# A change to a kernel

A Trainium2 kernel in raw Bass. Each change is traced through the code before it is run; then its result is given, and at the end why.

## The inputs

From the reference program:

~~~python
D_MODEL = 1024
BATCH = 1
SEQ = 512
DEPTH = 2
GRID_W = 64
Q_BLOCK = 128
ROPE_THETA = 10000.0
EPS = 1e-6
N_HEADS_A = 8
N_KV_A = 2
GROUP_A = N_HEADS_A // N_KV_A
HEAD_DIM_A = 64
WIDTH_A = N_HEADS_A * HEAD_DIM_A
N_HEADS_B = 8
Q_LORA = 384
KV_LORA = 256
QK_NOPE = 64
QK_ROPE = 32
V_DIM_B = 64
WIDTH_B = N_HEADS_B * V_DIM_B
IN_SIZES = (WIDTH_A, N_KV_A * HEAD_DIM_A, N_KV_A * HEAD_DIM_A, Q_LORA, KV_LORA, QK_ROPE, D_MODEL, D_MODEL)
IN_COLS = sum(IN_SIZES)
N_MOD = 6
N_EXPERTS = 16
N_GROUPS = 4
EXPERTS_PER_GROUP = N_EXPERTS // N_GROUPS
TOP_K = 2
D_EXPERT = 512
MOE_BLOCK = 128
kernel_name = "hybrid_gqa_mla_grouped_moe_encoder"
_drawn_inputs = setup_inputs
def setup_inputs(seed: int = 0) -> dict:
    key = jax.random.key(seed)
    ks = jax.random.split(key, 22)
    f32 = jnp.float32
    nrm = lambda k, shape, s: jax.random.normal(k, shape, f32) * s
    gain = lambda k, shape: 1.0 + 0.01 * jax.random.normal(k, shape, f32)
    return {
        "x": nrm(ks[0], (BATCH, SEQ, D_MODEL), 1.0),
        "c": nrm(ks[1], (BATCH, D_MODEL), 1.0),
        "w_ada": nrm(ks[2], (DEPTH, D_MODEL, N_MOD * D_MODEL), 0.5 * D_MODEL ** -0.5),
        "b_ada": nrm(ks[3], (DEPTH, N_MOD * D_MODEL), 0.01),
        "norm1": gain(ks[4], (DEPTH, D_MODEL)),
        "w_in": nrm(ks[5], (DEPTH, D_MODEL, IN_COLS), D_MODEL ** -0.5),
        "q_norm_a": gain(ks[6], (DEPTH, HEAD_DIM_A)),
        "k_norm_a": gain(ks[7], (DEPTH, HEAD_DIM_A)),
        "q_a_norm": gain(ks[8], (DEPTH, Q_LORA)),
        "kv_norm": gain(ks[9], (DEPTH, KV_LORA)),
        "w_q_b": nrm(ks[10], (DEPTH, Q_LORA, N_HEADS_B * (QK_NOPE + QK_ROPE)), Q_LORA ** -0.5),
        "w_kv_b": nrm(ks[11], (DEPTH, KV_LORA, N_HEADS_B * (QK_NOPE + V_DIM_B)), KV_LORA ** -0.5),
        "w_proj_a": nrm(ks[12], (DEPTH, WIDTH_A, D_MODEL), WIDTH_A ** -0.5),
        "w_proj_b": nrm(ks[13], (DEPTH, WIDTH_B, D_MODEL), WIDTH_B ** -0.5),
        "w_o": nrm(ks[14], (DEPTH, D_MODEL, D_MODEL), D_MODEL ** -0.5),
        "norm2": gain(ks[15], (DEPTH, D_MODEL)),
        "w_router": nrm(ks[16], (D_MODEL, N_EXPERTS), D_MODEL ** -0.5),
        "router_bias": nrm(ks[17], (N_EXPERTS,), 0.01),
        "w1": nrm(ks[18], (DEPTH, N_EXPERTS, D_MODEL, D_EXPERT), D_MODEL ** -0.5),
        "w3": nrm(ks[19], (DEPTH, N_EXPERTS, D_MODEL, D_EXPERT), D_MODEL ** -0.5),
        "w2": nrm(ks[20], (DEPTH, N_EXPERTS, D_EXPERT, D_MODEL), D_EXPERT ** -0.5),
        "norm_f": gain(ks[21], (D_MODEL,)),
    }
def setup_inputs(seed=0):
    import zlib
    import numpy as np
    out = dict(_drawn_inputs(seed))
    spreads = {}
    factors = {'norm1': 5.885,
     'q_norm_a': 8.0,
     'k_norm_a': 8.0,
     'q_a_norm': 8.0,
     'kv_norm': 8.0,
     'norm_f': 5.486}
    for name, (base, spread) in spreads.items():
        noise = np.random.default_rng([zlib.crc32(name.encode()), seed]).standard_normal(out[name].shape)
        drawn = base * np.exp(spread * noise) if base else spread * noise
        out[name] = __import__('jax').numpy.asarray(drawn.astype(out[name].dtype))
    for name, factor in factors.items():
        out[name] = (out[name] * factor).astype(out[name].dtype)
    return out
~~~

## The kernel

This version passes the check below. Parts that the changes do not touch are left out, as marked.

~~~python
from contextlib import ExitStack
import numpy as np
import concourse.bass as bass
from concourse import mybir
P = 128
D = 1024
SEQ = 512
NT = SEQ // P
NC = D // P
DEPTH = 2
NMOD = 6
GRID_W = 64
THETA = 10000.0
EPS = 1e-6
HD = 64
# ... lines 16 to 20 left out
Z_ITEMS = ((0, 512), (512, 256), (768, 384), (1152, 288))
Z_V, Z_QL, Z_KVL, Z_KR = 640, 768, 1152, 1408
E = 16
EG = 4
F = 512
# ... lines 26 to 52 stand in the diff
    c[:, C_UT:C_UT + P] = np.triu(np.ones((P, P), np.float32), 1)
    pos = np.arange(SEQ)
    row, col = (pos // GRID_W).astype(np.float32), (pos % GRID_W).astype(np.float32)
# ... lines 56 to 59 left out
        for at, f in ((cc, np.cos), (cs, np.sin)):
# ... lines 61 to 64 left out
    token = np.arange(NT)[None, :] * P + np.arange(P)[:, None]
    c[:, C_TK:C_TK + NT] = token
# ... lines 67 to 72 stand in the diff
    f32, i32 = mybir.dt.float32, mybir.dt.int32
    ALU = mybir.AluOpType
    ACT = mybir.ActivationFunctionType
    X = mybir.AxisListType.X
    b_ada_v = b_ada.rearrange("l (g q n) -> l g q n", q=4, n=512)
    mod_d = nc.dram_tensor("mod_d", [DEPTH, NMOD * D], f32, kind="Internal").ap()
    xn_d = nc.dram_tensor("xn_d", [SEQ, D], f32, kind="Internal").ap()
    ys_d = nc.dram_tensor("ys_d", [SEQ * 2, D], f32, kind="Internal").ap()
# ... lines 81 to 89 left out
    w1_v = w1.rearrange("l e (p c) f -> (l e) p c f", c=NC)
    w3_v = w3.rearrange("l e (p c) f -> (l e) p c f", c=NC)
    w2_v = w2.rearrange("l e (c p) n -> (l e) p c n", p=P)
    with ExitStack() as ctx:
        def sb(name, shape, dt=f32):
            return ctx.enter_context(nc.sbuf_tensor(name, shape, dt))
        def sem(name):
            return ctx.enter_context(nc.semaphore(name))
        ring = sb("ring", [P, R, 4096])
        x = sb("x", [P, NT, D])
        hT = sb("hT", [P, NC, SEQ])
        reg_a = sb("reg_a", [P, 4096])
# ... lines 102 to 105 left out
        reg_f = sb("reg_f", [P, 2048])
        cst = sb("cst", [P, C_N])
# ... lines 108 to 121 left out
        lsum = sb("lsum", [P, 4])
        linv = sb("linv", [P, 4])
# ... lines 124 to 135 stand in the diff
        sin_a = cst[:, C_SA:C_SA + 128].rearrange("p (t n) -> p t n", t=NT)
        cos_b = cst[:, C_CB:C_CB + 64].rearrange("p (t n) -> p t n", t=NT)
# ... lines 138 to 145 left out
        xg = reg_b[:, 0:2048].rearrange("p (b n) -> p b n", b=2)
        xsT = reg_b[:, 2048:4096].rearrange("p (b c n) -> p b c n", b=2, c=NC)
        u_s = reg_b[:, 4096:4608]
        sg_e = reg_b[:, 4608:5120]
        uT = reg_b[:, 5120:5632].rearrange("p (c n) -> p c n", c=4)
# ... lines 151 to 159 left out
        ysb = reg_d[:, 0:2048].rearrange("p (b n) -> p b n", b=2)
# ... lines 161 to 173 left out
        def rt(k):
            return reg_f[:, k * 64:(k + 1) * 64].rearrange("p (t e) -> p t e", t=NT)
# ... lines 176 to 184 stand in the diff
            return cur[:, 0, c:c + 1]
        def scale2(c):
            return cur[:, 3, c:c + 1]
# ... lines 188 to 193 stand in the diff
        def heads_kv(k):
            return ring[:, k % R, 3 * 384:3 * 384 + 2 * 512].rearrange("p (a n) -> p a n", a=2)
        bank = [ctx.enter_context(nc.psum_tensor(f"bank{k}", [P, 512], f32)) for k in range(8)]
# ... lines 197 to 218 left out
        cur2_s = sem("scale2_ready")
# ... lines 220 to 226 stand in the diff
        wm_s = sem("root_table_loaded")
# ... lines 228 to 230 left out
        tr_r = sem("transposes_ready")
# ... lines 232 to 258 left out
        xn_st = sem("normed_stored")
        lg_r = sem("logits_ready")
        sc_s = sem("router_scores")
        oh_s = sem("one_hots")
        rk_r = sem("ranks_ready")
# ... lines 264 to 271 stand in the diff
        u_s_s = sem("expert_hidden")
        y_r, y_e = sem("expert_out_ready"), sem("expert_out_read")
        ys_st = [sem(f"expert_out_stored{k}") for k in range(2)]
# ... lines 275 to 277 left out
        ov_sl = sem("extra_slots_of_tokens")
        ov_tp = sem("extra_table_psum_ready")
        ov_tb = sem("extra_table_ready")
# ... lines 281 to 295 left out
        def wait(eng, s, value):
            eng.wait_ge(s, value)
            eng.sem_inc(ticks, 1)
        def after(l):
# ... lines 300 to 307 stand in the diff
                    with eng.Fori(0, E) as e:
                        n = eng.value_load(cnt_i[0:1, bass.ds(e, 1)], min_val=0, max_val=SEQ)
# ... lines 310 to 313 left out
        def _(sp):
            sp.dma_start(cond[:, 0, :], c_in[0].rearrange("(p c) -> p c", c=NC)).then_inc(cond_in, 16)
            for r in range(ADA_PRE):
                sp.dma_start(slot(r, 2, AW), ada_v[0, 0][:, 2 * r:2 * r + 2, :]).then_inc(w_rdy[r], 16)
# ... lines 318 to 323 left out
            def load(k, dst_shape, src):
                a, n = dst_shape
                sp.dma_start(slot(k % R, a, n), src).then_inc(w_rdy[k % R], 16)
# ... lines 327 to 333 left out
            with sp.Fori(0, DEPTH) as l:
# ... lines 335 to 377 left out
                load(21, (4, 512), pb_v[l, :, :, 512:D])
# ... lines 379 to 433 stand in the diff
            for t in range(NT):
# ... lines 435 to 438 left out
        def _(pool):
            pool.dma_start(cst[:, :], consts).then_inc(c_in_s, 16)
# ... lines 441 to 450 left out
            with pool.Fori(0, DEPTH) as l:
# ... lines 452 to 458 left out
                for g in range(2):
                    if g == 0:
                        wait(pool, tr_r, l * TR + (TR_LAT + 5))
# ... lines 462 to 465 left out
                pool.dma_start(cur[:, 2:4, :], mod_d[l, 3 * D:5 * D].rearrange("(m p c) -> p m c", m=2, c=NC)).then_inc(cur2_ld, 16)
                wait(pool, o_e, l * UNITS + UNITS)
                pool.dma_start(g1_row, mod_d[l, 2 * D:3 * D].partition_broadcast(P)).then_inc(row_ld, 16)
                pool.dma_start(g2_row, mod_d[l, 5 * D:6 * D].partition_broadcast(P)).then_inc(row_ld, 16)
                pool.dma_start(nf_row, norm_f.partition_broadcast(P)).then_inc(row_ld, 16)
                for t in range(NT):
# ... lines 472 to 511 stand in the diff
                    pool.tensor_copy(idy[:, 0:1], table[:, bass.ds(e + E, 1)]).then_inc(ov_i, 1)
# ... lines 513 to 518 left out
                    wait(pool, ov_st, n * 16 + 16)
# ... lines 520 to 527 stand in the diff
        def _(act):
# ... lines 529 to 561 left out
            with act.Fori(0, DEPTH) as l:
# ... lines 563 to 666 left out
                act.wait_ge(lg_r, l + 1)
                A(reg_f[:, 0:64], bank[2][:, 0:64], ACT.Sigmoid).then_inc(sc_s, 1)
                def tokens_out(g, b, p0):
                    for k in range(2):
                        act.wait_ge(tr_r, g + (k + 1))
                        for c in range(4):
                            cc = 4 * k + c
# ... lines 674 to 681 stand in the diff
                    gu = g if last else g + 2
# ... lines 683 to 696 stand in the diff
                        for c in range(4):
# ... lines 698 to 701 left out
                    act.wait_ge(ov_h, n * 2 + 1)
# ... lines 703 to 709 stand in the diff
                act.wait_ge(x2, DEPTH * NT + t + 1)
# ... lines 711 to 713 left out
        def _(v):
            TT, TS, STT = v.tensor_tensor, v.tensor_scalar, v.scalar_tensor_tensor
# ... lines 716 to 723 left out
# ... lines 724 to 729 stand in the diff
            def mean_square(base, t):
                v.wait_ge(sq_s, base * NT + (t + 1))
                TS(ssq[:, t:t + 1], ssq[:, t:t + 1], 1.0 / D, EPS, ALU.mult, ALU.add).then_inc(ms_s, 1)
            def scaled(base, t):
# ... lines 734 to 736 left out
                return TS(xn[:, t, :], x[:, t, :], rstd[:, t:t + 1], None, ALU.mult).then_inc(xn_s, 1)
            def combine(layer, t):
# ... lines 739 to 741 left out
                STT(x[:, t, :], cy[t][:, 1, :], gw[:, 1, t:t + 1], x[:, t, :], ALU.mult, ALU.add).then_inc(x2, 1)
# ... lines 743 to 751 left out
            with v.Fori(0, DEPTH) as l:
# ... lines 753 to 934 left out
                with v.If(l < DEPTH - 1):
                    v.wait_ge(nb_s, l * 16 + 16)
# ... lines 937 to 966 stand in the diff
                    v.drain()
                    v.wait_ge(h3_r, at + 1)
# ... lines 969 to 990 stand in the diff
# ... lines 991 to 993 left out
                    for h in range(2):
                        v.wait_ge(ov_y, n * 2 + (h + 1))
                        cols = slice(h * 512, (h + 1) * 512)
# ... lines 997 to 1010 stand in the diff
                    combine(DEPTH - 1, t)
                if t:
# ... lines 1013 to 1017 left out
                    STT(xn[:, u, :], x[:, u, :], rstd[:, u:u + 1], nf_row, ALU.mult, ALU.mult).then_inc(out_s, 1)
        @block.tensor
        def _(pe):
# ... lines 1021 to 1045 left out
            with pe.Fori(0, DEPTH) as l:
# ... lines 1047 to 1213 left out
                logits(NT - 1).then_inc(lg_r, 1)
# ... lines 1215 to 1222 left out
                pe.wait_ge(oh_s, l + 1)
# ... lines 1224 to 1236 stand in the diff
                        pe.wait_ge(tr_e, g + (k - 1))
                        for c in range(4):
                            ins = pe.transpose(bank[(p0 + k) % 2][:, c * P:(c + 1) * P], xv[:, 4 * k + c, :], ident)
                        ins.then_inc(tr_r, 1)
                def up(tokens, w1s, w3s, s1, s3):
                    for s, bk, done in ((w1s, 4, s1), (w3s, 5, s3)):
# ... lines 1243 to 1245 left out
                        ins.then_inc(done, 1)
                def down(s, done):
                    w = slot(s, 4, D)
                    for n in range(2):
                        for c in range(4):
                            ins = pe.matmul(bank[6 + n][:, :], uT[:, c, :], w[:, c, n * 512:(n + 1) * 512],
                                            start=c == 0, stop=c == 3)
                        ins.then_inc(done, 1)
                def hidden_transposes(b):
# ... lines 1255 to 1309 stand in the diff
                    xv = xg[:, 0, :].rearrange("p (q c) -> p c q", c=NC)
# ... lines 1311 to 1315 left out
                    up(xsT[:, 0, :, :], 3, 4, ov_h, ov_h)
                    pe.wait_ge(ov_u, n + 1)
# ... lines 1318 to 1328 stand in the diff
    from concourse.bass_utils import run_bass_kernel_spmd
# ... lines 1330 to 1340 left out
~~~

## The check

Each version is built for the chip and then run in the instruction-level simulator with its race detector on. The run must end, and the outputs must be finite and agree with the reference within bounds. A version can fail by a data race, a semaphore race, a deadlock, NaN or inf, wrong values, a read of memory that it has not written, or a refusal by the build. The simulator fills memory that was never written with NaN and refuses most reads of bytes that still belong to an earlier tile.

## Change 1, to the kernel above

~~~diff
--- before.py
+++ after.py
@@ -26,27 +26,56 @@
 BIG = 3.0e38
 R = 6
 NONE = 2 * SEQ
-MIX_ITEMS = 24
-ITEMS = MIX_ITEMS + 3 * E
+ITEMS = 24
 LOADS = [2 if k in (8, 11, 16, 20) else 1 for k in range(ITEMS)]
 ADA_A, ADA_B = (4, 5, 6, 7), (9, 10, 12, 13)
 ADA_ITEM = ADA_A + ADA_B
 ADA_PRE = 4
 NX = 2 * D // P
 ADA_IN = 8
-TR = 90
+TR = 78
 UNITS = 32
+PASSES = 12
+EXPERT_RANK = (None, None, 9, 10, 0, 1, 2, 11, 12, 5, 6, 7, 8, 3, 4, 13)
+TILES = (((0, 0, 128),), ((1, 0, 128),), ((2, 0, 64), (3, 64, 64)), ((4, 0, 128),), ((5, 0, 128),), ((6, 0, 128),),
+         ((7, 0, 64), (8, 64, 64)), ((9, 0, 32), (9, 32, 32), (9, 64, 32), (10, 96, 32)), ((10, 0, 64), (11, 64, 64)),
+         ((11, 0, 32), (12, 32, 32), (12, 64, 32), (12, 96, 32)), ((13, 0, 128),),
+         ((14, 0, 32), (14, 32, 32), (14, 64, 32), (15, 96, 32)))
+RANKED = E - 2
+def rows_by_rank():
+    first, rows = [None] * RANKED, [0] * RANKED
+    for p, tiles in enumerate(TILES):
+        for j, at, n in tiles:
+            r = EXPERT_RANK[j]
+            if r is not None:
+                first[r] = p * P + at if first[r] is None else first[r]
+                rows[r] += n
+    return first, rows
+MOE_LOADS = ((0, 0, 0), (0, 1, 1), (1, 0, 2), (1, 1, 3), (0, 2, 4), (1, 2, 5),
+             (2, 0, 6), (3, 0, 7), (2, 1, 0), (3, 1, 1), (4, 0, 2), (4, 1, 3), (2, 2, 4), (3, 2, 6),
+             (5, 0, 7), (5, 1, 0), (4, 2, 1), (6, 0, 5), (6, 1, 2), (5, 2, 3),
+             (7, 0, 4), (8, 0, 6), (7, 1, 7), (8, 1, 0), (6, 2, 1),
+             (9, 0, 5), (10, 0, 2), (9, 1, 3), (10, 1, 4), (7, 2, 6), (8, 2, 0),
+             (11, 0, 7), (11, 1, 1), (9, 2, 5), (10, 2, 3), (12, 0, 0), (12, 1, 6), (11, 2, 2),
+             (13, 0, 4), (13, 1, 5), (12, 2, 7),
+             (14, 0, 0), (15, 0, 1), (14, 1, 6), (15, 1, 3), (13, 2, 4), (14, 2, 5), (15, 2, 7))
+MOE_SLOT = {(j, m): s for j, m, s in MOE_LOADS}
 TR_N1, TR_QK, TR_LAT, TR_N2, TR_X0 = 0, 8, 13, 34, 42
 TR_MLA = (18, 26)
 AW = 2048
 C_ID, C_UT, C_CA, C_SA, C_CB, C_SB, C_GW, C_EW, C_TK, C_RW, C_IO = 0, 128, 256, 384, 512, 576, 640, 644, 660, 664, 672
-C_N = 800
+C_TR, C_KE, C_P0, C_BC = 800, 816, 832, 848
+C_N = 876
 GQA_PAIRS = [(j, t) for j in range(4) for t in range(NT)]
 def slot_loads(k):
     return sum(LOADS[j] for j in range(k % R, k + 1, R))
 PRE = [1 if s < ADA_PRE else 0 for s in range(R)]
 def slot_total(s):
-    return sum(LOADS[s::R])
+    return (sum(LOADS[s::R]) if s < R else 0) + sum(1 for load in MOE_LOADS if load[2] == s)
+def moe_loads(j, m):
+    s = MOE_SLOT[j, m]
+    n = [load for load in MOE_LOADS if load[2] == s].index((j, m, s)) + 1
+    return n + (PRE[s] + sum(LOADS[s::R]) if s < R else 0)
 def constants():
     c = np.zeros((P, C_N), np.float32)
     c[:, C_ID:C_ID + P] = np.eye(P, dtype=np.float32)
@@ -67,6 +96,14 @@
     for k in range(2):
         c[:, C_RW + k * NT:C_RW + (k + 1) * NT] = 2 * token + k - NONE
     c[:, C_IO:C_IO + P] = np.arange(P)
+    for k in range(2):
+        c[:, C_TR + k * 8:C_TR + (k + 1) * 8:2] = token
+        c[:, C_TR + k * 8 + 1:C_TR + (k + 1) * 8:2] = 2 * token + k - NONE
+    c[:, C_KE:C_KE + E] = E - 1 - np.arange(E)
+    c[:, C_P0:C_P0 + PASSES + 1] = P * np.arange(PASSES + 1)
+    first, rows = rows_by_rank()
+    c[:, C_BC:C_BC + RANKED] = first
+    c[:, C_BC + RANKED:C_BC + 2 * RANKED] = rows
     return c
 def trunk(nc, x_in, c_in, w_ada, b_ada, norm1, w_in, q_norm_a, k_norm_a, q_a_norm, kv_norm, w_q_b,
           w_kv_b, w_proj_a, w_proj_b, w_o, norm2, w_router, router_bias, w1, w3, w2, norm_f, consts, out):
@@ -124,12 +161,14 @@
         cur = sb("cur", [P, 4, NC])
         gain1, gain2 = sb("gain1", [P, NC]), sb("gain2", [P, NC])
         flag_i = sb("flag_i", [1, 1], i32)
+        order_i = sb("order_i", [1, RANKED], i32)
+        lim = sb("lim", [P, 2, E])
         cond = sb("cond", [P, 2, NC])
         gw = sb("gw", [P, 2, NT])
         table = sb("table", [P, 2 * E], i32)
         cnt_i = sb("cnt_i", [P, E], i32)
-        idx = sb("idx", [P, 2], i32)
-        idy = sb("idy", [P, 2], i32)
+        idx = sb("idx", [P, 1], i32)
+        idy = sb("idy", [P, 1], i32)
         ident = cst[:, C_ID:C_ID + P]
         utri = cst[:, C_UT:C_UT + P]
         cos_a = cst[:, C_CA:C_CA + 128].rearrange("p (t n) -> p t n", t=NT)
@@ -176,9 +215,19 @@
         score, biased, oh1, oh2, r_a, r_b = (rt(k) for k in range(6))
         r_s = reg_f[:, 448:640]
         upto = r_s[:, 64:128].rearrange("p (t e) -> p t e", t=NT)
-        rank_k = reg_f[:, 736:744].rearrange("p (k t) -> p k t", k=2)
-        chosen = reg_f[:, 768:1024].rearrange("p (k t n) -> p k t n", k=2, t=NT)
+        oh12 = reg_f[:, 128:256].rearrange("p (k n) -> p k n", k=2)
+        oh_x = reg_f[:, 0:128].rearrange("p (k n) -> p k n", k=2)
+        row_k = reg_f[:, 744:752]
+        pass_k = reg_f[:, 752:760]
+        chosen = reg_f[:, 768:960].rearrange("p (q w n) -> p q w n", q=2 * NT, w=2)
+        chosen_x = reg_f[:, 768:1024].rearrange("p (k t n) -> p k t n", k=2, t=NT)
         slot_of = reg_f[:, 1024:2048].rearrange("p (q n) -> p q n", n=P)
+        def rr(k):
+            return reg_f[:, 1024 + k * 196:1024 + (k + 1) * 196].rearrange("p (e r) -> p e r", e=RANKED)
+        more, rank_oh, order_p = rr(0), rr(1), rr(2)
+        lim_p = reg_f[:, 1024 + 3 * 196:1024 + 5 * 196].rearrange("p (m e r) -> p m e r", m=2, e=RANKED)
+        beyond = reg_f[:, 1024:1024 + 8 * (PASSES + 1)].rearrange("p (q n) -> p q n", n=PASSES + 1)
+        in_pass = reg_f[:, 1152:1152 + 8 * PASSES].rearrange("p (q n) -> p q n", n=PASSES)
         def scale1(c):
             return cur[:, 1, c:c + 1]
         def shift1(c):
@@ -188,6 +237,10 @@
         def shift2(c):
             return cur[:, 2, c:c + 1]
         def slot(s, a, n):
+            if s == R:
+                return hT[:, :, :].rearrange("p c n -> p (c n)")[:, 0:a * n].rearrange("p (a n) -> p a n", a=a)
+            if s == R + 1:
+                return reg_a[:, 0:a * n].rearrange("p (a n) -> p a n", a=a)
             return ring[:, s, 0:a * n].rearrange("p (a n) -> p a n", a=a)
         def heads_q(k):
             return ring[:, k % R, 0:3 * 384].rearrange("p (a n) -> p a n", a=3)
@@ -220,7 +273,7 @@
         mod_st = sem("mod_stored")
         col_r = sem("mod_columns_ready")
         cur_s = sem("layer_mod_ready")
-        w_rdy = [sem(f"slot{k}_loaded") for k in range(R)]
+        w_rdy = [sem(f"slot{k}_loaded") for k in range(R + 2)]
         x2 = sem("x_after_moe")
         x1 = sem("x_after_mixer")
         sq_s = sem("square_sums")
@@ -264,8 +317,8 @@
         ds_s = sem("counts_and_slots")
         tp_r = sem("slot_table_psum_ready")
         tb_s = sem("slot_table_ready")
-        ix_s = sem("gather_index_ready")
-        iy_s = sem("scatter_index_ready")
+        ord_s = sem("expert_order_ready")
+        fl_s = sem("counts_beyond_rows_ready")
         xg_s = [sem(f"tokens_gathered{k}") for k in range(2)]
         h1_r, h3_r = sem("h1_ready"), sem("h3_ready")
         sge_s = sem("h1_sigmoid")
@@ -300,8 +353,8 @@
             return nc.s_assert_within(l + 1, 1, DEPTH - 1, skip_runtime_bounds_check_because="inside If(l < DEPTH - 1)")
         def extra_blocks(eng, blocks, tables, body, new_table=None):
             most = eng.value_load(flag_i[0:1, 0:1], min_val=0, max_val=SEQ)
-            with eng.If(most > P):
-                with eng.Fori(1, eng.snap((most + (P - 1)) >> 7)) as b:
+            with eng.If(most > 0):
+                with eng.Fori(0, eng.snap((most + (P - 1)) >> 7)) as b:
                     if new_table is not None:
                         new_table(eng.snap(blocks), eng.snap(tables))
                     eng.reg_add(tables, tables, 1)
@@ -379,55 +432,127 @@
                 for n, s in ((0, ya_r), (1, yb_r)):
                     wait(sp, s, l * 8 + 4)
                     load(22 + n, (NC, 512), wo_v[l, :, :, n * 512:(n + 1) * 512])
+                def load_w1(j, e):
+                    s = MOE_SLOT[j, 0]
+                    sp.dma_start(slot(s, NC, F), w1_v[l * E + e]).then_inc(w_rdy[s], 16)
+                def load_w3(j, e):
+                    s = MOE_SLOT[j, 1]
+                    sp.dma_start(slot(s, NC, F), w3_v[l * E + e]).then_inc(w_rdy[s], 16)
+                def load_w2(j, e):
+                    s = MOE_SLOT[j, 2]
+                    sp.dma_start(slot(s, 4, D), w2_v[l * E + e]).then_inc(w_rdy[s], 16)
                 wait(sp, ga_r, l * 8 + 8)
-                load(24, (NC, F), w1_v[l * E])
+                load_w1(0, 0)
                 wait(sp, gb_r, l * 8 + 8)
-                load(25, (NC, F), w3_v[l * E])
+                load_w3(0, 0)
                 wait(sp, ya_r, l * 8 + 8)
-                load(26, (NC, F), w1_v[l * E + 1])
+                load_w1(1, 1)
                 wait(sp, yb_r, l * 8 + 8)
-                load(27, (NC, F), w3_v[l * E + 1])
+                load_w3(1, 1)
                 wait(sp, wo_r, l * 8 + 8)
-                load(28, (4, D), w2_v[l * E])
-                load(29, (NC, F), w1_v[l * E + 2])
-                wait(sp, h1_r, l * E + 1)
-                load(30, (NC, F), w3_v[l * E + 2])
-                wait(sp, h3_r, l * E + 1)
-                load(31, (4, D), w2_v[l * E + 1])
-                with sp.Fori(0, 6) as i:
-                    e0 = l * E + 2 * i
-                    for r in range(2):
-                        k = 32 + 3 * r
-                        wait(sp, h1_r, e0 + (r + 2))
-                        load(k, (NC, F), w1_v[e0 + (r + 3)])
-                        wait(sp, h3_r, e0 + (r + 2))
-                        load(k + 1, (NC, F), w3_v[e0 + (r + 3)])
-                        wait(sp, y_r, (e0 + (r + 1)) * 2)
-                        load(k + 2, (4, D), w2_v[e0 + (r + 2)])
-                wait(sp, h1_r, l * E + 14)
-                load(68, (NC, F), w1_v[l * E + 15])
-                wait(sp, h3_r, l * E + 14)
-                load(69, (NC, F), w3_v[l * E + 15])
-                wait(sp, y_r, l * 2 * E + 26)
-                load(70, (4, D), w2_v[l * E + 14])
-                wait(sp, h1_r, l * E + 15)
-                load(71, (4, D), w2_v[l * E + 15])
-                wait(sp, h3_r, l * E + 15)
-                wait(sp, y_r, l * 2 * E + 28)
-                wait(sp, h1_r, l * E + 16)
+                load_w2(0, 0)
+                load_w2(1, 1)
+                wait(sp, ord_s, l + 1)
+                rank = [None if r is None else sp.value_load(order_i[0:1, r:r + 1], min_val=0, max_val=E - 1) for r in EXPERT_RANK]
+                wait(sp, lg_r, l + 1)
+                load_w1(2, rank[2])
+                wait(sp, xn_st, l * 64 + 64)
+                load_w1(3, rank[3])
+                wait(sp, h1_r, l * PASSES + 1)
+                load_w3(2, rank[2])
+                wait(sp, h3_r, l * PASSES + 1)
+                load_w3(3, rank[3])
+                wait(sp, h1_r, l * PASSES + 2)
+                load_w1(4, rank[4])
+                wait(sp, h3_r, l * PASSES + 2)
+                load_w3(4, rank[4])
+                wait(sp, y_r, (l * PASSES + 1) * 2)
+                load_w2(2, rank[2])
+                wait(sp, h1_r, l * PASSES + 3)
+                load_w2(3, rank[3])
+                wait(sp, h1_r, l * PASSES + 3)
+                load_w1(5, rank[5])
+                wait(sp, h3_r, l * PASSES + 3)
+                load_w3(5, rank[5])
+                wait(sp, h3_r, l * PASSES + 3)
+                load_w2(4, rank[4])
+                wait(sp, y_r, (l * PASSES + 2) * 2)
+                load_w1(6, rank[6])
+                wait(sp, h1_r, l * PASSES + 4)
+                load_w3(6, rank[6])
+                wait(sp, h3_r, l * PASSES + 4)
+                load_w2(5, rank[5])
+                wait(sp, y_r, (l * PASSES + 3) * 2)
+                load_w1(7, rank[7])
+                wait(sp, y_r, (l * PASSES + 3) * 2)
+                load_w1(8, rank[8])
+                wait(sp, h1_r, l * PASSES + 5)
+                load_w3(7, rank[7])
+                wait(sp, h3_r, l * PASSES + 5)
+                load_w3(8, rank[8])
+                wait(sp, y_r, (l * PASSES + 4) * 2)
+                load_w2(6, rank[6])
+                wait(sp, h1_r, l * PASSES + 6)
+                load_w1(9, rank[9])
+                wait(sp, h3_r, l * PASSES + 6)
+                load_w1(10, rank[10])
+                wait(sp, y_r, (l * PASSES + 5) * 2)
+                load_w3(9, rank[9])
+                wait(sp, h1_r, l * PASSES + 7)
+                load_w3(10, rank[10])
+                wait(sp, h1_r, l * PASSES + 7)
+                load_w2(7, rank[7])
+                wait(sp, h3_r, l * PASSES + 7)
+                load_w2(8, rank[8])
+                wait(sp, h3_r, l * PASSES + 7)
+                load_w1(11, rank[11])
+                wait(sp, y_r, (l * PASSES + 6) * 2)
+                load_w3(11, rank[11])
+                wait(sp, h1_r, l * PASSES + 8)
+                load_w2(9, rank[9])
+                wait(sp, h3_r, l * PASSES + 8)
+                load_w2(10, rank[10])
+                wait(sp, y_r, (l * PASSES + 7) * 2)
+                load_w1(12, rank[12])
+                wait(sp, y_r, (l * PASSES + 7) * 2)
+                load_w3(12, rank[12])
+                wait(sp, h1_r, l * PASSES + 9)
+                load_w2(11, rank[11])
+                wait(sp, h3_r, l * PASSES + 9)
+                load_w1(13, rank[13])
+                wait(sp, y_r, (l * PASSES + 8) * 2)
+                load_w3(13, rank[13])
+                wait(sp, h1_r, l * PASSES + 10)
+                load_w2(12, rank[12])
+                wait(sp, h1_r, l * PASSES + 10)
+                load_w1(14, rank[14])
+                wait(sp, h3_r, l * PASSES + 10)
+                load_w1(15, rank[15])
+                wait(sp, h3_r, l * PASSES + 10)
+                load_w3(14, rank[14])
+                wait(sp, y_r, (l * PASSES + 9) * 2)
+                load_w3(15, rank[15])
+                wait(sp, h1_r, l * PASSES + 11)
+                load_w2(13, rank[13])
+                wait(sp, h3_r, l * PASSES + 11)
+                load_w2(14, rank[14])
+                wait(sp, y_r, (l * PASSES + 10) * 2)
+                load_w2(15, rank[15])
+                wait(sp, h1_r, l * PASSES + PASSES)
+                wait(sp, y_r, (l * PASSES + 10) * 2)
                 with sp.If(l < DEPTH - 1):
                     for i in range(3):
                         load_z(after(l), i)
-                wait(sp, y_r, l * 2 * E + 2 * E)
+                wait(sp, y_r, (l * PASSES + PASSES) * 2)
                 def body(e, n):
                     wait(sp, ov_free, n + 1)
                     sp.dma_start(slot(3, NC, F), w1_v[l * E + e]).then_inc(ov_w, 16)
                     sp.dma_start(slot(4, NC, F), w3_v[l * E + e]).then_inc(ov_w, 16)
                     sp.dma_start(slot(5, 4, D), w2_v[l * E + e]).then_inc(ov_w, 16)
-                wait(sp, ds_s, l + 1)
+                wait(sp, fl_s, l + 1)
                 extra_blocks(sp, n_ov, n_tab, body)
                 for b in range(2):
-                    wait(sp, ys_st[b], l * 128 + 128)
+                    wait(sp, ys_st[b], l * 96 + 96)
                 wait(sp, ov_all, l + 1)
                 for t in range(NT):
                     sp.dma_start(cy[t].rearrange("p k n -> p (k n)"), ys_d.rearrange("(t p k) n -> t p (k n)", p=P, k=2)[t]).then_inc(cg_s[t], 16)
@@ -472,40 +597,25 @@
                     wait(pool, xn_s, l * 2 * NT + NT + t + 1)
                     pool.dma_start(xn_d[t * P:(t + 1) * P, :], xn[:, t, :]).then_inc(xn_st, 16)
                 wait(pool, xn_st, l * 64 + 64)
-                def gather(e, b, n_wait):
-                    if n_wait is not None:
-                        wait(pool, tr_r, n_wait)
-                    if isinstance(e, int):
-                        tokens = table[:, e:e + 1]
-                    else:
-                        tokens = idx[:, b:b + 1]
-                        pool.tensor_copy(tokens, table[:, bass.ds(e, 1)]).then_inc(ix_s, 1)
-                        wait(pool, ix_s, l * 12 + (e - 2))
-                    pool.indirect_dma_start(xg[:, b, :], None, xn_d, bass.IndirectOffsetOnAxis(tokens, 0),
+                def gather(p):
+                    b = p % 2
+                    if p >= 2:
+                        wait(pool, tr_r, l * TR + (TR_X0 + 2 if p == 2 else TR_X0 + 3 * (p - 2) + 1))
+                    pool.indirect_dma_start(xg[:, b, :], None, xn_d, bass.IndirectOffsetOnAxis(table[:, p:p + 1], 0),
                                             bounds_check=SEQ - 1, oob_is_err=False).then_inc(xg_s[b], 16)
-                def scatter(e, b):
-                    wait(pool, y_e, (l * E + e) * 2 + 2)
-                    if isinstance(e, int):
-                        rows = table[:, E + e:E + e + 1]
-                    else:
-                        rows = idy[:, b:b + 1]
-                        pool.tensor_copy(rows, table[:, bass.ds(e + E, 1)]).then_inc(iy_s, 1)
-                        wait(pool, iy_s, l * 12 + (e + 1))
-                    pool.indirect_dma_start(ys_d, bass.IndirectOffsetOnAxis(rows, 0), ysb[:, b, :], None,
+                def scatter(p):
+                    b = p % 2
+                    wait(pool, y_e, (l * PASSES + p) * 2 + 2)
+                    pool.indirect_dma_start(ys_d, bass.IndirectOffsetOnAxis(table[:, PASSES + p:PASSES + p + 1], 0), ysb[:, b, :], None,
                                             bounds_check=2 * SEQ - 1, oob_is_err=False).then_inc(ys_st[b], 16)
                 wait(pool, tb_s, l + 1)
                 wait(pool, x1, l * 8 + 8)
-                gather(0, 0, None)
-                gather(1, 1, None)
-                gather(2, 0, l * TR + (TR_X0 + 2))
-                with pool.Fori(0, 6) as i:
-                    for r in range(2):
-                        f = 2 * i + r
-                        gather(f + 3, (3 + r) % 2, l * TR + (TR_X0 + 4) + f * 3)
-                        scatter(f, r)
-                gather(15, 1, l * TR + (TR_X0 + 4 + 12 * 3))
-                for f in range(12, E):
-                    scatter(f, f % 2)
+                for p in range(3):
+                    gather(p)
+                for p in range(PASSES):
+                    if p + 3 < PASSES:
+                        gather(p + 3)
+                    scatter(p)
                 def body(e, n):
                     wait(pool, ov_free, n + 1)
                     pool.tensor_copy(idx[:, 0:1], table[:, bass.ds(e, 1)]).then_inc(ov_i, 1)
@@ -520,8 +630,9 @@
                     pool.sem_inc(ov_free, 1)
                 def new_table(n, m):
                     for b in range(2):
-                        wait(pool, ys_st[b], l * 128 + 128)
+                        wait(pool, ys_st[b], l * 96 + 96)
                     wait(pool, ov_tb, m + 1)
+                wait(pool, fl_s, l + 1)
                 extra_blocks(pool, n_ov, n_tab, body, new_table)
                 pool.sem_inc(ov_all, 1)
         @block.scalar
@@ -674,8 +785,8 @@
                             ins = A(xsT[:, b, cc, :], bank[(p0 + k) % 2][:, c * P:(c + 1) * P], ACT.Identity,
                                     scale=scale2(cc), bias=shift2(cc))
                         ins.then_inc(tr_e, 1)
-                def expert(e, p, g, first=False, last=False):
-                    act.wait_ge(h1_r, l * E + e + 1)
+                def expert(e, p, g, last=False):
+                    act.wait_ge(h1_r, l * PASSES + e + 1)
                     A(sg_e, bank[4][:, :], ACT.Sigmoid).then_inc(sge_s, 1)
                     if not last:
                         tokens_out(g, 1 - p, p)
@@ -683,14 +794,8 @@
                     act.wait_ge(tr_r, gu + 1)
                     A(uT[:, :, :], bank[(p if not last else 1)][:, :], ACT.Copy).then_inc(tr_e, 1)
                 tokens_out(l * TR + TR_X0, 0, 0)
-                expert(0, 0, l * TR + TR_X0 + 2, first=True)
-                for e in (1, 2):
-                    expert(e, e % 2, l * TR + (TR_X0 + 2 + 3 * e))
-                with act.Fori(0, 6) as i:
-                    for r in range(2):
-                        e = 2 * i + (3 + r)
-                        expert(e, (3 + r) % 2, l * TR + (TR_X0 + 2 + 9 + 3 * r) + i * 6)
-                expert(15, 1, l * TR + (TR_X0 + 2 + 45), last=True)
+                for e in range(PASSES):
+                    expert(e, e % 2, l * TR + (TR_X0 + 2 + 3 * e), last=e == PASSES - 1)
                 def body(e, n):
                     for k in range(2):
                         act.wait_ge(ov_t, n * 3 + (k + 1))
@@ -703,7 +808,7 @@
                     A(sg_e, bank[4][:, :], ACT.Sigmoid).then_inc(ov_g, 1)
                     act.wait_ge(ov_t, n * 3 + 3)
                     A(uT[:, :, :], bank[0][:, :], ACT.Copy).then_inc(ov_te, 1)
-                wait(act, ds_s, l + 1)
+                wait(act, fl_s, l + 1)
                 extra_blocks(act, n_ov, n_tab, body)
             warm_root(DEPTH + 1)
             for t in range(NT):
@@ -724,6 +829,8 @@
             v.wait_ge(x_in_s, 16 * NT)
             v.sem_inc(x2, NT)
             v.wait_ge(c_in_s, 16 * 5)
+            v.tensor_copy(lim[:, 0, 0:2], cst[:, C_P0:C_P0 + 2])
+            v.memset(lim[:, 1, 0:2], float(P))
             v.wait_ge(b_in, 16)
             v.wait_ge(ada_ps, ADA_PRE)
             TT(mod_q, bank[0][:, :], mod_q, ALU.add).then_inc(ada_ev, 1)
@@ -937,30 +1044,71 @@
                     v.wait_ge(nm_r, l + 1)
                     TT(mod_c[:, :, :].rearrange("p m c -> p (m c)"), bank[7][:, 0:2 * NC],
                        bias_c[:, :, :].rearrange("p m c -> p (m c)"), ALU.add)
-                for k, oh in ((0, oh1), (1, oh2)):
-                    TT(chosen[:, k, :, 0:E], oh, cst[:, C_TK:C_TK + NT].unsqueeze(2).broadcast_to([P, NT, E]), ALU.mult)
-                    TT(chosen[:, k, :, E:2 * E], oh,
-                       cst[:, C_RW + k * NT:C_RW + (k + 1) * NT].unsqueeze(2).broadcast_to([P, NT, E]), ALU.mult)
                 v.wait_ge(rk_r, l + 1)
                 rank = bank[3][:, 0:NT * E].rearrange("p (t e) -> p t e", t=NT)
-                TT(r_b, oh1, rank, ALU.mult)
-                TT(biased, oh2, rank, ALU.mult)
-                v.drain()
-                v.tensor_reduce(rank_k[:, 0, :], r_b, X, ALU.add)
-                v.tensor_reduce(rank_k[:, 1, :], biased, X, ALU.add)
-                v.tensor_copy(cnt_i[:, :], bank[3][:, NT * E:(NT + 1) * E])
-                v.tensor_reduce(r_s[0:1, 160:161], bank[3][0:1, NT * E:(NT + 1) * E], X, ALU.max)
-                v.drain()
-                v.tensor_copy(flag_i[:, :], r_s[0:1, 160:161])
-                def slots_of_tokens(done):
+                count = bank[3][:, NT * E:(NT + 1) * E]
+                key = r_s[:, 64:80]
+                STT(key, count, float(E), cst[:, C_KE:C_KE + E], ALU.mult, ALU.add)
+                v.drain()
+                TT(more, key[:, 2:E].unsqueeze(1).broadcast_to([P, RANKED, RANKED]),
+                   key[:, 2:E].unsqueeze(2).broadcast_to([P, RANKED, RANKED]), ALU.is_gt)
+                v.drain()
+                v.tensor_reduce(r_s[:, 80:80 + RANKED], more, X, ALU.add)
+                v.drain()
+                TT(rank_oh, r_s[:, 80:80 + RANKED].unsqueeze(2).broadcast_to([P, RANKED, RANKED]),
+                   cst[:, C_IO:C_IO + RANKED].unsqueeze(1).broadcast_to([P, RANKED, RANKED]), ALU.is_equal)
+                v.drain()
+                TT(order_p[0:1], rank_oh[0:1].rearrange("p e r -> p r e"),
+                   cst[0:1, C_IO + 2:C_IO + E].unsqueeze(1).broadcast_to([1, RANKED, RANKED]), ALU.mult)
+                for m in range(2):
+                    TT(lim_p[:, m], rank_oh,
+                       cst[:, C_BC + m * RANKED:C_BC + (m + 1) * RANKED].unsqueeze(1).broadcast_to([P, RANKED, RANKED]), ALU.mult)
+                v.drain()
+                v.tensor_reduce(r_s[0:1, 96:96 + RANKED], order_p[0:1], X, ALU.add)
+                v.tensor_reduce(lim[:, :, 2:E], lim_p, X, ALU.add)
+                v.drain()
+                v.tensor_copy(order_i[:, :], r_s[0:1, 96:96 + RANKED]).then_inc(ord_s, 1)
+                TT(r_b, rank, lim[:, 0:1, :].broadcast_to([P, NT, E]), ALU.add)
+                TT(biased, rank, lim[:, 1:2, :].broadcast_to([P, NT, E]), ALU.is_ge)
+                v.drain()
+                STT(r_b, biased, float(2 * P * PASSES), r_b, ALU.mult, ALU.add)
+                v.drain()
+                rb_k = reg_f[:, 320:384].unsqueeze(1).broadcast_to([P, 2, NT * E])
+                TT(oh_x, oh12, rb_k, ALU.mult)
+                v.drain()
+                v.tensor_reduce(row_k, reg_f[:, 0:128].rearrange("p (q e) -> p q e", e=E), X, ALU.add)
+                v.drain()
+                TT(beyond, row_k.unsqueeze(2).broadcast_to([P, 2 * NT, PASSES + 1]),
+                   cst[:, C_P0:C_P0 + PASSES + 1].unsqueeze(1).broadcast_to([P, 2 * NT, PASSES + 1]), ALU.is_ge)
+                v.drain()
+                v.tensor_reduce(pass_k, beyond[:, :, 1:PASSES + 1], X, ALU.add)
+                TT(in_pass, beyond[:, :, 0:PASSES], beyond[:, :, 1:PASSES + 1], ALU.subtract)
+                v.drain()
+                STT(pass_k, pass_k, -float(P), row_k, ALU.mult, ALU.add)
+                TT(chosen, in_pass.unsqueeze(2).broadcast_to([P, 2 * NT, 2, PASSES]),
+                   cst[:, C_TR:C_TR + 4 * NT].rearrange("p (q w) -> p q w", w=2).unsqueeze(3).broadcast_to([P, 2 * NT, 2, PASSES]), ALU.mult)
+                v.drain()
+                def slots_of_tokens(at, done):
                     TT(slot_of, cst[:, C_IO:C_IO + P].unsqueeze(1).broadcast_to([P, 2 * NT, P]),
-                       reg_f[:, 736:744].unsqueeze(2).broadcast_to([P, 2 * NT, P]), ALU.is_equal).then_inc(done, 1)
-                def take_table(done):
-                    v.tensor_copy(table[:, 0:E], bank[3][:, P:P + E])
-                    TS(table[:, E:2 * E], bank[3][:, P + E:P + 2 * E], float(NONE), None, ALU.add).then_inc(done, 1)
-                slots_of_tokens(ds_s)
+                       at.unsqueeze(2).broadcast_to([P, 2 * NT, P]), ALU.is_equal).then_inc(done, 1)
+                def take_table(n, done):
+                    v.tensor_copy(table[:, 0:n], bank[3][:, P:P + n])
+                    TS(table[:, n:2 * n], bank[3][:, P + n:P + 2 * n], float(NONE), None, ALU.add).then_inc(done, 1)
+                slots_of_tokens(pass_k, ds_s)
+                TT(r_b, rank, lim[:, 1:2, :].broadcast_to([P, NT, E]), ALU.subtract)
+                TT(key, count, lim[:, 1, :], ALU.subtract)
+                v.drain()
+                TT(oh_x, oh12, rb_k, ALU.mult)
+                TS(key, key, 0.0, None, ALU.max)
+                v.drain()
+                v.tensor_reduce(row_k, reg_f[:, 0:128].rearrange("p (q e) -> p q e", e=E), X, ALU.add)
+                v.tensor_copy(cnt_i[:, :], key)
+                v.tensor_reduce(r_s[0:1, 160:161], key[0:1, :], X, ALU.max)
+                v.drain()
+                TS(row_k, row_k, float(P), None, ALU.add)
+                v.tensor_copy(flag_i[:, :], r_s[0:1, 160:161]).then_inc(fl_s, 1)
                 v.wait_ge(tp_r, l + 1)
-                take_table(tb_s)
+                take_table(PASSES, tb_s)
                 def hidden(at):
                     v.wait_ge(sge_s, at + 1)
                     TT(u_s, bank[4][:, :], sg_e, ALU.mult)
@@ -969,22 +1117,16 @@
                     TT(u_s, bank[5][:, :], u_s, ALU.mult).then_inc(u_s_s, 1)
                 def put_out(f, p):
                     for n in range(2):
-                        v.wait_ge(y_r, (l * E + f) * 2 + (n + 1))
+                        v.wait_ge(y_r, (l * PASSES + f) * 2 + (n + 1))
                         cols = slice(n * 512, (n + 1) * 512)
                         TT(ysb[:, p, cols], bank[6 + n][:, :], g2_row[:, cols], ALU.mult).then_inc(y_e, 1)
-                for e in range(3):
-                    hidden(l * E + e)
-                    if e:
+                for e in range(PASSES + 1):
+                    if e < PASSES:
+                        hidden(l * PASSES + e)
+                    if e >= 1:
+                        if e >= 3:
+                            v.wait_ge(ys_st[(e - 1) % 2], l * 96 + 16 * ((e - 1) // 2))
                         put_out(e - 1, (e - 1) % 2)
-                with v.Fori(0, 6) as i:
-                    for r in range(2):
-                        hidden(l * E + 2 * i + (3 + r))
-                        v.wait_ge(ys_st[r], l * 128 + (i * 16 + 16))
-                        put_out(2 * i + (2 + r), r)
-                hidden(l * E + 15)
-                for f in (14, 15):
-                    v.wait_ge(ys_st[f % 2], l * 128 + 112)
-                    put_out(f, f % 2)
                 def body(e, n):
                     v.wait_ge(ov_g, n + 1)
                     TT(u_s, bank[4][:, :], sg_e, ALU.mult)
@@ -997,14 +1139,18 @@
                         TT(ysb[:, 0, cols], bank[6 + h][:, :], g2_row[:, cols], ALU.mult).then_inc(ov_ye, 1)
                 def new_table(n, m):
                     v.wait_ge(ov_free, n + 1)
-                    TS(rank_k, rank_k, -float(P), None, ALU.add)
+                    TS(row_k, row_k, -float(P), None, ALU.add)
+                    for k, oh in ((0, oh1), (1, oh2)):
+                        TT(chosen_x[:, k, :, 0:E], oh, cst[:, C_TK:C_TK + NT].unsqueeze(2).broadcast_to([P, NT, E]), ALU.mult)
+                        TT(chosen_x[:, k, :, E:2 * E], oh,
+                           cst[:, C_RW + k * NT:C_RW + (k + 1) * NT].unsqueeze(2).broadcast_to([P, NT, E]), ALU.mult)
                     v.drain()
-                    slots_of_tokens(ov_sl)
+                    slots_of_tokens(row_k, ov_sl)
                     v.wait_ge(ov_tp, m + 1)
-                    take_table(ov_tb)
-                v.wait_ge(ys_st[0], l * 128 + 128)
-                v.wait_ge(ys_st[1], l * 128 + 128)
-                wait(v, ds_s, l + 1)
+                    take_table(E, ov_tb)
+                v.wait_ge(ys_st[0], l * 96 + 96)
+                v.wait_ge(ys_st[1], l * 96 + 96)
+                wait(v, fl_s, l + 1)
                 extra_blocks(v, n_ov, n_tab, body, new_table)
             for t in range(NT + 1):
                 if t < NT:
@@ -1224,13 +1370,13 @@
                 pe.matmul(bank[3][:, 0:NT * E], utri, r_a, start=True, stop=False)
                 pe.matmul(bank[3][:, E:NT * E], ones[:, :], upto[:, 0:NT - 1, :], start=False, stop=True)
                 pe.matmul(bank[3][:, NT * E:(NT + 1) * E], ones[:, :], upto[:, NT - 1, :], start=True, stop=True).then_inc(rk_r, 1)
-                def slot_table(done):
+                def slot_table(n, per_token, done):
                     for q in range(2 * NT):
-                        ins = pe.matmul(bank[3][:, P:P + 2 * E], slot_of[:, q, :], chosen[:, q // NT, q % NT, :],
+                        ins = pe.matmul(bank[3][:, P:P + 2 * n], slot_of[:, q, :], per_token(q),
                                         start=q == 0, stop=q == 2 * NT - 1)
                     ins.then_inc(done, 1)
                 pe.wait_ge(ds_s, l + 1)
-                slot_table(tp_r)
+                slot_table(PASSES, lambda q: chosen[:, q, :, :].rearrange("p w n -> p (w n)"), tp_r)
                 def token_transposes(g, p0, b, first=False):
                     xv = xg[:, b, :].rearrange("p (q c) -> p c q", c=NC)
                     for k in range(2):
@@ -1255,55 +1401,53 @@
                     for c in range(4):
                         ins = pe.transpose(bank[b][:, c * P:(c + 1) * P], u_s[:, c * P:(c + 1) * P], ident)
                     return ins
-                def loaded(s, n):
-                    pe.wait_ge(w_rdy[s], l * (16 * slot_total(s)) + n * 16)
-                def nth(k):
-                    return PRE[k % R] + slot_loads(k)
-                def expert(e, p, g, slots, loads, gat, first=False, last=False):
-                    loaded(slots[0], loads[0])
+                def loaded(j, m):
+                    s = MOE_SLOT[j, m]
+                    pe.wait_ge(w_rdy[s], l * (16 * slot_total(s)) + 16 * moe_loads(j, m))
+                def places(p):
+                    return sorted({j for j, at, n in TILES[p]})
+                def up_tiles(p, m, bk, c):
+                    for j, at, n in TILES[p]:
+                        ins = pe.matmul(bank[bk][at:at + n, :], xsT[:, p % 2, c, at:at + n], slot(MOE_SLOT[j, m], NC, F)[:, c, :],
+                                        start=c == 0, stop=c == NC - 1)
+                    return ins
+                def down_tiles(p):
+                    for j in places(p):
+                        loaded(j, 2)
+                    for h in range(2):
+                        for c in range(4):
+                            for j, at, n in TILES[p]:
+                                ins = pe.matmul(bank[6 + h][at:at + n, :], uT[:, c, at:at + n],
+                                                slot(MOE_SLOT[j, 2], 4, D)[:, c, h * 512:(h + 1) * 512], start=c == 0, stop=c == 3)
+                        ins.then_inc(y_r, 1)
+                pe.wait_ge(xg_s[0], l * 96 + 16)
+                token_transposes(l * TR + TR_X0, 0, 0)
+                for p in range(PASSES):
+                    g = l * TR + (TR_X0 + 2 + 3 * p)
                     pe.wait_ge(tr_e, g - 1)
-                    for s, n, bk, done in ((slots[0], loads[0], 4, h1_r), (slots[1], loads[1], 5, h3_r)):
-                        loaded(s, n)
-                        wv = slot(s, NC, F)
+                    for m, done in ((0, h1_r), (1, h3_r)):
+                        for j in places(p):
+                            loaded(j, m)
                         for c in range(NC):
-                            if first and c == 4:
+                            if p == 0 and c == 4:
                                 pe.wait_ge(tr_e, g)
-                            ins = pe.matmul(bank[bk][:, :], xsT[:, p, c, :], wv[:, c, :], start=c == 0, stop=c == NC - 1)
+                            ins = up_tiles(p, m, 4 + m, c)
                         ins.then_inc(done, 1)
-                    if not last:
-                        pe.wait_ge(xg_s[1 - p], l * 128 + gat)
-                        token_transposes(g, p, 1 - p)
-                    if not first:
-                        loaded(slots[2], loads[2])
+                    if p + 1 < PASSES:
+                        pe.wait_ge(xg_s[(p + 1) % 2], l * 96 + 16 * ((p + 1) // 2 + 1))
+                        token_transposes(g, p % 2, (p + 1) % 2)
+                    if p >= 1:
                         pe.wait_ge(tr_e, g)
-                        if not (isinstance(e, int) and e == 1):
-                            pe.wait_ge(y_e, (l * E + e - 1) * 2)
-                        down(slots[2], y_r)
-                    pe.wait_ge(u_s_s, l * E + e + 1)
-                    gu = g if last else g + 2
+                        if p >= 2:
+                            pe.wait_ge(y_e, (l * PASSES + p - 1) * 2)
+                        down_tiles(p - 1)
+                    pe.wait_ge(u_s_s, l * PASSES + p + 1)
+                    gu = g + 2 if p + 1 < PASSES else g
                     pe.wait_ge(tr_e, gu - 1)
-                    hidden_transposes(1 if last else p).then_inc(tr_r, 1)
-                pe.wait_ge(xg_s[0], l * 128 + 16)
-                token_transposes(l * TR + TR_X0, 0, 0)
-                expert(0, 0, l * TR + (TR_X0 + 2), (0, 1), (nth(MIX_ITEMS), nth(MIX_ITEMS + 1)), 16, first=True)
-                def items(e):
-                    return [MIX_ITEMS + 2 + 3 * (e - 1) + q for q in range(3)]
-                for e in (1, 2):
-                    it = items(e)
-                    expert(e, e % 2, l * TR + (TR_X0 + 2 + 3 * e), [k % R for k in it], [nth(k) for k in it],
-                           16 * ((e + 1) // 2 + 1))
-                with pe.Fori(0, 6) as i:
-                    for r in range(2):
-                        it = items(3 + r)
-                        expert(2 * i + (3 + r), (3 + r) % 2, l * TR + (TR_X0 + 2 + 9 + 3 * r) + i * 6,
-                               [k % R for k in it], [i + nth(k) for k in it],
-                               i * 16 + 16 * ((4 + r) // 2 + 1))
-                it = items(15)
-                expert(15, 1, l * TR + (TR_X0 + 2 + 45), [k % R for k in it], [nth(k) for k in it], 0, last=True)
-                loaded((ITEMS - 1) % R, nth(ITEMS - 1))
+                    hidden_transposes(p % 2).then_inc(tr_r, 1)
                 pe.wait_ge(tr_e, l * TR + TR)
-                pe.wait_ge(y_e, (l * E + 15) * 2)
-                down((ITEMS - 1) % R, y_r)
+                pe.wait_ge(y_e, (l * PASSES + PASSES - 1) * 2)
+                down_tiles(PASSES - 1)
                 def body(e, n):
                     pe.wait_ge(ov_w, n * 48 + 48)
                     pe.wait_ge(ov_x, n * 16 + 16)
@@ -1318,11 +1462,11 @@
                     hidden_transposes(0).then_inc(ov_t, 1)
                     pe.wait_ge(ov_te, n * 3 + 3)
                     down(5, ov_y)
-                pe.wait_ge(y_e, l * 2 * E + 2 * E)
-                wait(pe, ds_s, l + 1)
+                pe.wait_ge(y_e, (l * PASSES + PASSES) * 2)
+                wait(pe, fl_s, l + 1)
                 def new_table(n, m):
                     pe.wait_ge(ov_sl, m + 1)
-                    slot_table(ov_tp)
+                    slot_table(E, lambda q: chosen_x[:, q // NT, q % NT, :], ov_tp)
                 extra_blocks(pe, n_ov, n_tab, body, new_table)
 def kernel(**inputs):
     import concourse.bacc as bacc
~~~

### Trace

1. Hunks in order.
- Constants: `ITEMS` 24, `TR` 78, `PASSES` 12, `TILES`, `MOE_LOADS` over slots 0..7, `C_N` 876.
- `constants`: columns 800..875.
- SBUF: `order_i`, `lim` added; `idx`, `idy` narrowed.
- `reg_f` views: `oh_x`, `row_k`, `pass_k`, `chosen`, `more`, `rank_oh`, `order_p`, `lim_p`, `beyond`, `in_pass`.
- `slot`: 6 is `hT`, 7 is `reg_a`.
- Semaphores: eight `w_rdy`; `ord_s`, `fl_s` replace `ix_s`, `iy_s`.
- `extra_blocks`: starts at block 0.
- SP: 48 unrolled expert loads, `ys_st` 96 a layer.
- Pool: 12 gathers and scatters.
- ACT: 12 passes.
- Vector: `lim` seed, ranking, row table, overflow counts, bank 3 reads, `put_out`.
- PE: `slot_table(n, ...)`, tiled matmuls into banks 4..7.

2. Counts. `tr_r` reaches 42 + 2 + 3·11 + 1 = 78 = `TR`. Six gathers and six scatters per buffer give 6·16 = 96. Gather 2 waits for `tr_r` 44, gather 3 for 46, gather 11 for 70. The `xg` buffer of gather 3 is read by the transposes that raise 45 and 46; that of gather 11 by those ending at 44 + 24 + 2 = 70. `put_out(2)` waits for `ys_st[0]` 16, `put_out(11)` for `ys_st[1]` 80, the fifth scatter of that buffer. In the last pass PE writes `hidden_transposes(11 % 2)`, bank 1, which ACT reads under `last`. All agree.

3. Does a load overwrite a slot still in use? Pass p raises `h1_r` and `h3_r` to p+1; its down raises `y_r` to 2(p+1). Places 10 and 11 span passes 7-8 and 8-9.
- Slot 0: (0,0), h1 1, (2,1), h3 3, (5,1), h3 5, (8,1), h3 7, (8,2), y 14, (12,0), h1 10, (14,0).
- Slot 1: (0,1), h3 1, (3,1), h3 3, (4,2), y 8, (6,2), y 12, (11,1), h3 10, (15,0).
- Slot 2: (1,0), h1 2, (4,0), h1 4, (6,1), h3 6, (10,0), h1 9, (11,2).
- Slot 3: (1,1), h3 2, (4,1), h3 4, (5,2), y 10, (9,1), h3 8, (10,2), y 18, (15,1).
- Slot 4: (0,2), y 2, (2,2), y 6, (7,0), h1 7, (10,1), h3 9, (13,0), h1 11, (13,2).
- Slot 5: (1,2), y 4, (6,0), h1 6, (9,0), h1 8, (9,2), y 16, (13,1), h3 11, (14,2).
- Slot 6: `lg_r`, (2,0), h1 3, (3,2), y 6, (8,0), h1 7, (7,2), y 14, (12,1), h3 10, (14,1).
- Slot 7: `xn_st`, (3,0), h1 3, (5,0), h1 5, (7,1), h3 7, (11,0), h1 10, (12,2), y 20, (15,2).
Each wait names the last reader of the previous content. Before `load_z`, h1 12 frees slots 0 and 1 and y 20 frees slot 2. The body of `load_z` and the other users of `hT` and `reg_a` are left out.

4. Can SP and PE block each other? PE raises h1 p+1, h3 p+1, then the `y_r` of pass p-1. At `wait h1_r 3`, (2,0), (3,0) and (0,2) are already issued. At `wait h3_r 8`, (9,1) and (10,1) are. At `wait y_r 14`, (7,2) and (8,2) are. At `wait h1_r 12`, (14,0) and (15,0) are. Every awaited count depends on loads issued above it, so no cycle appears.

5. Are the tiled matmuls legal and do the groups disturb one another? Outputs start at partitions 0, 32, 64, 96 with 32 columns, or 0 and 64 with 64. The Trainium skill, "TensorE: Matmul & The Clock Gate", gives 0/32/64/96 as tile positions, the column taken from the output's start partition. It also calls the fourth quadrant's XBUS unsupported for a hardware bug, while reporting 4×4 packing as measured; no refusal follows from that. Each `start=c == 0` clears written-bits only in its own quadrants, and the tiles of one pass cover disjoint quadrants. All are column tiles with 128 rows. The sums stay separate.

6. Arithmetic of the table. Ranks 0..13 each occur once in `EXPERT_RANK`. Place 10 holds rows 992..1087 and place 11 rows 1088..1183, both contiguous. `key` = 16·count + 15 − e is unique, so `rank_oh` is a permutation. `lim[:, :, 0:2]` is seeded with 0, 128 and 128, 128 before the loop; columns 2..15 come from the reduce, followed by a drain. A token beyond its rows gets row ≥ 3072, `in_pass` 0 and `pass_k` ≥ 1536, which matches no slot. For overflow, `row_k` = rank − rows + 128, and `new_table` subtracts 128 before block 0. The values hold; the test on `n` inside `extra_blocks` is left out.

7. Overlaps in `reg_f`. `key` (512..527) overwrites `upto` after `v.wait_ge(rk_r, l + 1)`, which follows PE's last read. `oh_x` (0..127) overwrites `biased` after the drain behind its `STT`. `lim_p` ends at 1024 + 980 = 2004, inside 2048. `beyond` (1024..1127) and `in_pass` (1152..1247) are disjoint, and `slot_of` overwrites both after a drain. `cnt_i` is written before the drain that precedes the `fl_s` increment. These close on the drains.

8. Bank 3. `rank` is `bank[3][:, 0:64]` and `count` is `bank[3][:, 64:80]`. The vector stream now reads:
`slots_of_tokens(pass_k, ds_s)`, whose `TT` raises `ds_s` to 1 in layer 0,
then `TT(r_b, rank, lim[:, 1:2, :]..., ALU.subtract)`,
then `TT(key, count, lim[:, 1, :], ALU.subtract)`.
PE runs `pe.wait_ge(ds_s, l + 1)` and at once eight matmuls into `bank[3][:, 128:152]`, all 128 partitions. Is either side ordered after the other? PE waits only for `ds_s`, raised before the two reads. The vector engine meets `v.wait_ge(tp_r, l + 1)` only after them, and `fl_s`, which follows the reads, is awaited by PE only after the twelve passes. In the old code the reads of `rank` and of the counts stood above the drains and above `slots_of_tokens(ds_s)`. The columns differ, but the Trainium skill, "PSUM — Partial Sum Buffer", states that a TensorE write and a VectorE read of one bank and quadrant collide even at disjoint columns. Both engines are released by the same increment, and no semaphore separates them on any schedule. This is an unordered bank conflict.

9. Remaining places. The removed `ix_s` and `iy_s` waits guarded copies into `idx` and `idy` that are gone; the gathers read `table` after `tb_s`. `order_i` is read by SP after `ord_s`. In `new_table`, PE's `slot_table(E, ...)` follows `ov_sl`, and the vector reads bank 3 only after `ov_tp`. SBUF grows by a few hundred bytes per partition. On register use for fourteen `value_load` results the Trainium skill does not say.

10. Weighing. Counts, slot reuse and table values close. A refusal over the partition-96 tiles or registers is possible but rests on no printed line. The bank 3 conflict of step 8 is present on every schedule, in layer 0, before the first gather. The forecast is a data race on bank 3 between `slot_table` and the reads of `rank` and `count`.

Verdict before the run: it fails with a data race (chance of passing: 17 in 100).

### Result

The version failed with a data race.

~~~text
PsumBankConflict: PSUM bank conflict (core 0): PE WRITE(bank3) and the earlier DVE READ(bank3) both use PSUM bank 3, partitions 0-31, and nothing orders them: the earlier instruction is DVE instruction #567 and engine PE is only synchronized with DVE instructions through #565.
Prior Instruction I-4513 : DVE TensorTensor out=[dt.float32@reg_f_set+512:[[2048, 128], [1, 16]]] in=[dt.float32@bank3_set+64:[[512, 128], [1, 16]], dt.float32@lim_set+16:[[32, 128], [1, 16]]] op=AluOpType.subtract 
Current Instruction I-7066 :  PE Matmult wait:S[counts_and_slots]>=R[PE_tmp_7058] out=[dt.float32@bank3_set+128:[[512, 128], [1, 24]]] in=[dt.float32@reg_f_set+768:[[2048, 128], [1, 24]], dt.float32@reg_f_set+1024:[[2048, 128], [1, 128]]] start_tensor_calc=True stop_tensor_calc=False tile_size=(128, 128) tile_position=(0, 0) 
~~~

## Trying a fix

Step 8 of the trace found this fault. DVE #567 is the `TT(key, count, lim[:, 1, :], ALU.subtract)` reading bank 3; the PE write is the first `slot_table` matmul, released by `counts_and_slots`, whose increment covers DVE only through #565. The neighbouring `rank` subtract needs the same cure.

~~~diff
--- before.py
+++ after.py
@@ -1088,4 +1088,6 @@
                 TT(chosen, in_pass.unsqueeze(2).broadcast_to([P, 2 * NT, 2, PASSES]),
                    cst[:, C_TR:C_TR + 4 * NT].rearrange("p (q w) -> p q w", w=2).unsqueeze(3).broadcast_to([P, 2 * NT, 2, PASSES]), ALU.mult)
+                TT(r_b, rank, lim[:, 1:2, :].broadcast_to([P, NT, E]), ALU.subtract)
+                TT(key, count, lim[:, 1, :], ALU.subtract)
                 v.drain()
                 def slots_of_tokens(at, done):
@@ -1096,6 +1098,4 @@
                     TS(table[:, n:2 * n], bank[3][:, P + n:P + 2 * n], float(NONE), None, ALU.add).then_inc(done, 1)
                 slots_of_tokens(pass_k, ds_s)
-                TT(r_b, rank, lim[:, 1:2, :].broadcast_to([P, NT, E]), ALU.subtract)
-                TT(key, count, lim[:, 1, :], ALU.subtract)
                 v.drain()
                 TT(oh_x, oh12, rb_k, ALU.mult)
~~~

Both subtracts now stand before a drain and before the instruction that raises `ds_s`, so PE writes bank 3 after them. By then `r_b` and `key` have no pending reader: `oh_x` and `more` lie behind drains, and `slot_of` touches neither. No count or space changes. The remaining risk is a fault hidden behind this one, such as a left-out user of `hT` or `reg_a`, or the fourteen loaded registers. A pass is more likely than not. Chance of passing: 72 in 100.

The patched version passed the check.

The run confirms that moving both reads of bank 3 above the increment of `ds_s` closes the conflict, and the check found no second fault behind it; the patched version was not run on a chip. The patch cures the fault. It gives up only the overlap of the two subtracts with `slot_table`, which was the fault itself; the rest of the change stands. `new_table` needs no mending, since `ov_sl` and `ov_tp` order its uses of bank 3.

## Why change 1 failed

The deciding rule is that PSUM accesses by two engines must be ordered per bank and quadrant, as the Trainium skill, "PSUM — Partial Sum Buffer", states; disjoint columns do not help. Before the change, every read of `rank` and of the counts stood above the last drain preceding `slots_of_tokens(ds_s)`. By that page, a chip raises `PSUM_COLLISION` if the two accesses coincide, and colliding reads mostly return wrong data, here the overflow rows and counts (not run).

The trace in hindsight. Step 8 decided it. Two of its phrases are inexact by the printed code: the old count reads stood between the two drains, not above both, and the `ds_s` increment releases only PE, since the vector engine raises it and runs on. The runs settle the doubts of steps 5, 9 and 10 for the builder: the partition-96 tiles and fourteen `value_load` results were accepted. The patched version leaves the counts, slot order and table arithmetic of steps 2 to 6 unchanged, which supports them in the simulator only. It moves the writes of `r_b` and `key` by the two subtracts. Step 7 weighs neither of these two writes, only the earlier write of `key` over `upto`; drains stand between them and the readers of the old values, and between them and the readers of the new ones. Step 3 rested on left-out lines for `load_z`, `hT` and `reg_a`; step 6 for the test on `n`.

To carry over. When a PSUM read or write is placed after an instruction that increments a semaphore, check whether the engine released by that increment reads or writes the same bank and quadrant with nothing else ordering the two; disjoint columns do not separate them.
